# A change to a kernel

A Trainium2 kernel in raw Bass. Each change is traced through the code before it is run; then its result is given, and at the end why.

## The inputs

From the reference program:

~~~python
D_MODEL = 1024
BATCH = 1
SEQ = 256
DEPTH = 2
N_MIXERS = 2
HEAD_DIM = 64
MEM_LEN = 256
MEM_HEADS = 4
MIX_HEADS = D_MODEL // HEAD_DIM - MEM_HEADS
SWA_Q_HEADS = MIX_HEADS
SWA_KV_HEADS = MIX_HEADS // 4
WINDOW = 128
BLOCK = 128
DIFF_HEADS = MIX_HEADS // 2
DIFF_V_DIM = 2 * HEAD_DIM
N_EXPERTS = 64
TOP_K = 8
N_GROUPS = 8
TOPK_GROUPS = 4
EXPERT_HIDDEN = D_MODEL // 4
SHARED_HIDDEN = D_MODEL // 4
ROUTED_SCALE = 2.5
MOE_BLOCK = 256
DN_ALPHA = (2.0 * DEPTH) ** 0.25
DN_BETA = (8.0 * DEPTH) ** -0.25
LN_EPS = 1e-5
NEG = -1e30
kernel_name = 'hybrid_swa_sink_diffattn_memxattn_moe_deepnorm'
_drawn_inputs = setup_inputs
def setup_inputs(seed: int = 0) -> dict:
    key = jax.random.key(seed)
    ks = jax.random.split(key, 24)
    D = D_MODEL
    n_a = (DEPTH + 1) // 2
    n_b = DEPTH // 2
    sd = D ** -0.5
    nrm = lambda k, shape, scale: jax.random.normal(k, shape, jnp.float32) * scale
    qa, kva = SWA_Q_HEADS * HEAD_DIM, SWA_KV_HEADS * HEAD_DIM
    qb, vb = DIFF_HEADS * 2 * HEAD_DIM, DIFF_HEADS * DIFF_V_DIM
    mq = MEM_HEADS * HEAD_DIM
    w_in_a = jnp.concatenate([nrm(ks[0], (n_a, D, qa + kva), sd),
                              nrm(ks[1], (n_a, D, kva), sd * DN_BETA),
                              nrm(ks[2], (n_a, D, mq), sd)], axis=-1)
    w_in_b = jnp.concatenate([nrm(ks[3], (n_b, D, 2 * qb), sd),
                              nrm(ks[4], (n_b, D, vb), sd * DN_BETA),
                              nrm(ks[5], (n_b, D, mq), sd)], axis=-1)
    w_mem_kv = jnp.concatenate([nrm(ks[6], (DEPTH, D, mq), sd),
                                nrm(ks[7], (DEPTH, D, mq), sd * DN_BETA)], axis=-1)
    return {
        'x': nrm(ks[8], (BATCH, SEQ, D), 1.0),
        'mem': nrm(ks[9], (BATCH, MEM_LEN, D), 1.0),
        'w_in_a': w_in_a,
        'sinks': nrm(ks[10], (n_a, SWA_Q_HEADS), 0.5),
        'w_in_b': w_in_b,
        'lambda_qk': nrm(ks[11], (n_b, 4, HEAD_DIM), 0.1),
        'subln_g': 1.0 + nrm(ks[12], (n_b, DIFF_V_DIM), 0.02),
        'w_mem_kv': w_mem_kv,
        'w_out': nrm(ks[13], (DEPTH, D, D), sd * DN_BETA),
        'ln_g': 1.0 + nrm(ks[14], (DEPTH, 2, D), 0.02),
        'ln_b': nrm(ks[15], (DEPTH, 2, D), 0.02),
        'w_router': nrm(ks[16], (DEPTH, D, N_EXPERTS), sd),
        'router_bias': nrm(ks[17], (DEPTH, N_EXPERTS), 0.01),
        'w_gate': nrm(ks[18], (DEPTH, N_EXPERTS, D, EXPERT_HIDDEN), sd),
        'w_up': nrm(ks[19], (DEPTH, N_EXPERTS, D, EXPERT_HIDDEN), sd),
        'w_down': nrm(ks[20], (DEPTH, N_EXPERTS, EXPERT_HIDDEN, D), EXPERT_HIDDEN ** -0.5 * DN_BETA),
        'w_shared_gate': nrm(ks[21], (DEPTH, D, SHARED_HIDDEN), sd),
        'w_shared_up': nrm(ks[22], (DEPTH, D, SHARED_HIDDEN), sd),
        'w_shared_down': nrm(ks[23], (DEPTH, SHARED_HIDDEN, D), SHARED_HIDDEN ** -0.5 * DN_BETA),
    }
def setup_inputs(seed=0):
    import zlib
    import numpy as np
    out = dict(_drawn_inputs(seed))
    spreads = {}
    factors = {'sinks': 2.99, 'subln_g': 3.894}
    for name, (base, spread) in spreads.items():
        noise = np.random.default_rng([zlib.crc32(name.encode()), seed]).standard_normal(out[name].shape)
        drawn = base * np.exp(spread * noise) if base else spread * noise
        out[name] = __import__('jax').numpy.asarray(drawn.astype(out[name].dtype))
    for name, factor in factors.items():
        out[name] = (out[name] * factor).astype(out[name].dtype)
    return out
~~~

## The kernel

This version passes the check below. Parts that the changes do not touch are left out, as marked.

~~~python
import math
from contextlib import ExitStack
import numpy as np
import concourse.bass as bass
from concourse import mybir
F32 = mybir.dt.float32
BF16 = mybir.dt.bfloat16
F32R = mybir.dt.float32r
I32 = mybir.dt.int32
ALU = mybir.AluOpType
ACT = mybir.ActivationFunctionType
AX_X = mybir.AxisListType.X
P = 128
D = 1024
# ... lines 15 to 19 left out
MIX_HEADS = D // HD - MEM_HEADS
KV_HEADS = MIX_HEADS // 4
DIFF_HEADS = MIX_HEADS // 2
NE = 64
NGROUP = 8
PER_GROUP = NE // NGROUP
TOPK_GROUPS = 4
HID = D // 4
# ... lines 28 to 33 left out
KT = D // P
TT = SEQ // P
FT = HID // P
SLOTS = 64
TILE_SLOTS = SLOTS // TT
NO_SLOT = 1.0e6
RING = 4
SLOT_F32 = 3 * KT * HID
PAIRS = NE // 2
UNROLL = RING // 2
STEPS = PAIRS // UNROLL
OCTET = 8
OCT_PAIRS = OCTET // 2
OCTETS = NE // OCTET
RES_PAIR = 16
RES_STEP = RES_PAIR // UNROLL
RES_OCTET = RES_PAIR // OCT_PAIRS
# ... lines 51 to 64 left out
def build_trunk(nc, x_in, mem_in, w_in_a, sinks, w_in_b, lambda_qk, subln_g, w_mem_kv, w_out, ln_g, ln_b,
# ... lines 66 to 71 left out
        [("mem", 2 * pair + h, n, 0) for pair in range(MEM_HEADS // 2) for n in range(TT) for h in range(2)]
        + [("self", h, n, c) for h in range(DIFF_HEADS) for n in range(TT) for c in range(2)],
    ]
    def keys_of(job):
        return MEM if job[0] == "mem" else (job[2] + 1) * P
    def has_product(layer, job):
        return layer == 0 or job[0] == "mem" or job[3] == 1
    products = [[j for j, job in enumerate(jobs[l]) if has_product(l, job)] for l in range(DEPTH)]
    plan = [
# ... lines 81 to 93 stand in the diff
        for name, who, where in plan[l]:
            G[l, name] = len(readers)
            readers += who
            bank_no += where
    slot_table = [
        [("in1", 0), ("in0", 1), ("memkv", 2), ("out0", 3), ("shared", 1), ("out1", 0)],
        [("memkv", 2), ("in1", 3), ("in0", 0), ("in3", 2), ("in2", 1), ("out0", 2), ("out1", 1), ("shared", 0)],
    ]
    first_experts = [(0, 1, 2, 3), (1, 0, 3, 2)]
    downs_behind = [{"out0": (0, 1), "shared": (3,), "out1": (2,)}, {"in2": (0,), "out1": (3,), "shared": (2,)}]
# ... lines 104 to 112 left out
    assert NE % RING == 0
    with ExitStack() as ctx:
        def sb(name, shape, dt=F32):
            return ctx.enter_context(nc.sbuf_tensor(name, shape, dt))
        named = {}
        def sem(name):
            if name not in named:
                named[name] = ctx.enter_context(nc.semaphore(name))
            return named[name]
        ring = sb("ring", [P, RING, SLOT_F32])
        home = sb("home", [P, 2, KT * HID])
        x = sb("x", [P, TT, D])
        xT = sb("xT", [P, KT, SEQ])
        memT = sb("memT", [P, KT, MEM])
        acc = sb("acc", [P, TT, D])
        lnrow = sb("lnrow", [P, 2, D])
        work_at = nc.sbuf_base
        work = sb("work", [P, 9216])
        xhalf_at = nc.sbuf_base
        xhalf = sb("xhalf", [P, 2, TT, D], F32R)
        def over(name, shape, at, dt=F32):
            return nc.alloc_sbuf_tensor_at(name, shape, dt, offset=at)
        qT = work[:, 0:1536].rearrange("p (t n) -> p t n", n=SEQ)
        kT = work[:, 1536:3072].rearrange("p (t n) -> p t n", n=SEQ)
        v = work[:, 3072:4608].rearrange("p (t n) -> p t n", n=768)
        qmT = work[:, 4608:5120].rearrange("p (t n) -> p t n", n=SEQ)
        kmT = work[:, 5120:5632].rearrange("p (t n) -> p t n", n=MEM)
        vm = work[:, 5632:6144].rearrange("p (t n) -> p t n", n=MEM_HEADS * HD)
        mixT = work[:, 6144:8192].rearrange("p (t n) -> p t n", n=SEQ)
        heads = over("heads", [P, TT, 768], xhalf_at + 8192)
        memnat = over("memnat", [P, TT, D], xhalf_at + 8192)
        xg = work[:, 0:4096].rearrange("p (k s) -> p k s", k=KT)
        hidrow = work[:, 4096:4352]
        hT = [work[:, c:c + 256].rearrange("p (f s) -> p f s", f=FT) for c in (4352, 8960)]
        sg = work[:, 4608:4864]
        yhalf = over("yhalf", [P, 2, D], work_at + 4 * 5120, F32R)
# ... lines 149 to 157 stand in the diff
        prob = [scratch[:, 1028 + i * 257:1028 + (i + 1) * 257] for i in range(3)] + [work[:, 8192:8449]]
        soft = [over(f"soft{i}", [P, 256], xhalf_at + 1024 * i) for i in range(3)] + [work[:, 8450:8706]]
        softT = [over(f"softT{i}", [P, 2, P], xhalf_at + 4096 + 1024 * i) for i in range(2)]
        negmax = sb("negmax", [P, 32])
        rowsum = sb("rowsum", [P, 32])
        rden = sb("rden", [P, 32])
        ident = sb("ident", [P, P])
        ident_bf = sb("ident_bf", [P, P], BF16)
        ones = sb("ones", [P, P], BF16)
        zeros = sb("zeros", [P, 512], BF16)
        before = sb("before", [P, P], BF16)
# ... lines 169 to 174 left out
        biasrow = sb("biasrow", [P, DEPTH, NE])
        lamrow = sb("lamrow", [P, 4, HD])
        sublnrow = sb("sublnrow", [P, 2 * HD])
        lamv = sb("lamv", [P, 8])
        lamp = sb("lamp", [P, 2, HD])
        eps = sb("eps", [P, 1])
        stats = sb("stats", [P, TT, 2, 6])
        mv = sb("mv", [P, TT, 2])
        std = sb("std", [P, TT, 1])
        rstd = sb("rstd", [P, TT, 1])
        hsq, hstd, hrstd = (lamrow[:, i, 0:12] for i in range(3))
# ... lines 186 to 194 stand in the diff
        cmp2 = sb("cmp2", [P, TT, NGROUP, NGROUP])
        grank = sb("grank", [P, TT, NGROUP])
        gmask = sb("gmask", [P, TT, NGROUP])
# ... lines 198 to 204 stand in the diff
        slot_parts = sb("slot_parts", [P, 2 * TT, 3])
        gsum = sb("gsum", [P, TT])
        grec = sb("grec", [P, TT])
        rank = sb("rank", [P, TT, NE])
        cmax = sb("cmax", [P, 1])
        more = sb("more", [P, 3])
        nround = sb("nround", [P, 1])
        nround_i = sb("nround_i", [P, DEPTH], I32)
        banks = [ctx.enter_context(nc.psum_tensor(f"bank{i}", [P, 512], F32)) for i in range(8)]
        yb = banks[0:2]
# ... lines 215 to 224 stand in the diff
            return w.rearrange("(p f) n -> p f n", f=FT)
        def item_loads(it):
            l, name = it
            s = ring[:, slot_of[it], :]
            if name == "memkv" and l == 1:
                view = item_view(it, 512)
                return [(view[:, :, c:c + 256], by_row_run(w_mem_kv[l])[:, :, c:c + 256]) for c in (0, 256)]
            if name == "memkv":
                return [(s[:, 0:KT * 512].rearrange("p (k n) -> p k n", k=KT), by_row_run(w_mem_kv[l]))]
            if name == "shared":
# ... lines 235 to 249 left out
        def expert_loads(s, g, u, dn):
            n = KT * HID
            return [(s[:, 0:n].rearrange("p (k n) -> p k n", k=KT), by_row_run(g)),
                    (s[:, n:2 * n].rearrange("p (k n) -> p k n", k=KT), by_row_run(u)),
                    (s[:, 2 * n:3 * n].rearrange("p (f n) -> p f n", f=FT), by_row_pair(dn))]
        def item_view(it, n):
            return ring[:, slot_of[it], 0:KT * n].rearrange("p (k n) -> p k n", k=KT)
        def expert_view(slot):
            n = KT * HID
            s = ring[:, slot, :]
            return (s[:, 0:2 * n].rearrange("p (j k f) -> p k j f", j=2, k=KT),
                    s[:, 2 * n:3 * n].rearrange("p (f n) -> p f n", f=FT))
        def last_group(it):
            l, name = it
            return G[l, {"memkv": "vm", "in0": "q2" if l == 0 else "q5", "in1": "qm" if l == 0 else "k5", "in2": "vd", "in3": "qm",
                         "out0": "y2", "out1": "y3"}[name]]
        def resident_view(part, e):
            if part == 2:
                return x[:] if e == 0 else memT[:].rearrange("p (f j) n -> p f (j n)", f=FT)
            if part == 0:
                return home[:, e, :].rearrange("p (k n) -> p k n", k=KT)
            if e == 0:
                return lnrow[:].rearrange("p i (k n) -> p (i k) n", n=HID)
# ... lines 273 to 275 left out
        def used(sp, it):
            if it[1] == "shared":
# ... lines 278 to 285 left out
        def evacuated(eng, g):
            eng.wait_ge(sem("read_by_" + readers[g]), readers[:g + 1].count(readers[g]))
        def bank_free(pe, g):
            earlier = [o for o in range(g) if bank_no[o] == bank_no[g]]
            if earlier:
                evacuated(pe, earlier[-1])
# ... lines 292 to 295 left out
        def bank_at(g):
            return banks[bank_no[g]]
        def score_bank(s):
            return banks[4 + s % 2]
# ... lines 300 to 308 left out
        def _(sp):
# ... lines 310 to 330 left out
            def reload_down(l, units, i, b, kept=False):
                sp.wait_ge(sem(f"down_done_{l}"), 2 * units)
                for e in range(2):
                    if kept and kept_down(l, e):
                        sp.sem_inc(sem(f"down_landed{2 * b + e}_{l}"), 16)
# ... lines 336 to 346 left out
            def reload_gate(l, units, i, b, kept=False):
                sp.wait_ge(sem(f"gated_{l}"), units)
                for k in (2 * b, 2 * b + 1):
                    if kept:
                        sp.sem_inc(sem(f"gate_landed{k}_{l}"), 16)
                    else:
                        expert(l, i, k, 0)
            def reload_up(l, units, i, b, kept=False):
                sp.wait_ge(sem(f"hidden_{l}"), units)
                for k in (2 * b, 2 * b + 1):
                    if kept:
                        sp.sem_inc(sem(f"up_landed{k}_{l}"), 16)
# ... lines 359 to 366 left out
            rows = [(lamrow[:], lambda_qk[0].rearrange("(o a) b -> o a b", o=1).broadcast_to([P, 4, HD])),
                    (sublnrow[:], subln_g.broadcast_to([P, 2 * HD])),
                    (biasrow[:], router_bias.rearrange("(o a) b -> o a b", o=1).broadcast_to([P, DEPTH, NE]))]
            rows += [(wr[:, l], by_row_run(w_router[l])) for l in range(DEPTH)]
            assert len(rows) == ROWS
            def load_norm(n, extra):
                sp.wait_ge(sem(f"hidden_{n // 2}"), extra * PAIRS + (RES_PAIR + 1))
                for i, w in enumerate((ln_g, ln_b)):
                    sp.dma_start(lnrow[:, i, :], w[n // 2, n % 2:n % 2 + 1, :].broadcast_to([P, D])).then_inc(sem(f"lnrow{n}"), 16)
            extra = None
            for l in range(DEPTH):
                for k, it in enumerate(pre[l]):
                    if previous[it] is not None:
                        used(sp, previous[it])
                    elif l > 0:
                        last_user = (slot_of[it] - expert_slot0[l - 1]) % RING
                        sp.wait_ge(sem(f"down_done_{l - 1}"), extra * NE + (NE - RING + 2 * (last_user // 2) + 2))
                    load(it)
                    if l == 0 and k == RING - 1:
                        for dst, src in rows:
                            sp.dma_start(dst, src).then_inc(sem("rows"), 16)
                        for i, w in enumerate((ln_g, ln_b)):
                            sp.dma_start(lnrow[:, i, :], w[0, 0:1, :].broadcast_to([P, D])).then_inc(sem("lnrow0"), 16)
# ... lines 390 to 394 left out
                for n, k in enumerate(first_experts[l]):
# ... lines 396 to 402 left out
                    if n == 2:
# ... lines 404 to 408 left out
                        filled(sp, G[l, "xr1"] + 1)
# ... lines 410 to 417 left out
                with sp.Fori(1, RES_STEP - 1) as i:
# ... lines 419 to 426 left out
                with sp.Fori(RES_STEP, STEPS - 2) as i:
# ... lines 428 to 438 left out
                with sp.If(extra > 0):
                    with sp.Fori(0, extra) as r:
# ... lines 441 to 443 left out
                        for e in range(2):
                            sp.sem_inc(sem(f"down_rest{e}_{l}"), 16)
                        reload(l, before + 2, 0, 1)
                        reload_down(l, before + 1, 0, 0)
                        with sp.Fori(1, RES_STEP) as i:
# ... lines 449 to 456 left out
                        with sp.Fori(RES_STEP + 1, STEPS) as i:
# ... lines 458 to 465 left out
            for t in range(TT - 1):
                sp.wait_ge(sem("normed"), 2 * TT * DEPTH - TT + t + 1)
                store(t, slice(0, D))
            sp.wait_ge(sem("half_normed"), 1)
            store(TT - 1, slice(0, D // 2))
            sp.wait_ge(sem("normed"), 2 * TT * DEPTH)
            store(TT - 1, slice(D // 2, D))
            sp.wait_ge(sem("out"), 16 * (TT + 1))
        @block.gpsimd
        def _(pool):
# ... lines 476 to 482 left out
            step(pool.memset(ident[:], 0.0))
            step(pool.affine_select(out=ident[:], in_=ident[:], compare_op=ALU.not_equal, fill=1.0, base=0,
                                    pattern=[[-1, P]], channel_multiplier=1))
            step(pool.tensor_copy(ident_bf[:], ident[:]))
# ... lines 487 to 553 left out
        def _(pe):
            pe.wait_ge(sem("const"), IDENT)
            def turn_rows(src, g, t, half):
                bank_free(pe, g)
                for k in range(4):
                    last = pe.transpose(bank_at(g)[:, k * P:(k + 1) * P], src[:, t, 4 * half + k:D:KT], ident[:])
# ... lines 560 to 572 left out
            for l in range(DEPTH):
                def tiles(name, w, c0, moving, first, last, n=2):
                    g = G[l, name]
                    if first == 0:
                        bank_free(pe, g)
                    for u in range(first, last):
# ... lines 579 to 583 left out
                def memory_keys(first, last):
                    tiles("km", item_view((l, "memkv"), 512), 0, memT, first, last)
                def memory_values(first, last):
                    g = G[l, "vm"]
                    if first == 0:
                        bank_free(pe, g)
                    for u in range(first, last):
# ... lines 591 to 617 left out
                if l == 0:
# ... lines 619 to 622 left out
                    for n in range(4):
                        evacuated(pe, G[l, "x"] + n)
# ... lines 625 to 639 left out
                    for name in ("k0", "k1", "v", "q0"):
                        evacuated(pe, G[0, name])
                else:
# ... lines 643 to 649 left out
                    for n in range(4):
                        evacuated(pe, G[1, "x"] + n)
# ... lines 652 to 656 left out
                    for name in ("km", "vm", "qm"):
                        evacuated(pe, G[1, name])
                def filler_0(i):
# ... lines 660 to 681 left out
                    elif i == 8:
                        landed(pe, (0, "memkv"))
                        for n in range(4):
                            evacuated(pe, G[0, "mem"] + n)
# ... lines 686 to 766 left out
                def scores(pair):
                    if l == 0 and pair[0] in (8, 16):
                        evacuated(pe, G[0, "q1" if pair[0] == 8 else "q2"])
                    elif l == 0 and pair[0] == 24:
                        evacuated(pe, G[0, "qm"])
                        evacuated(pe, G[0, "km"])
                    elif l == 1 and pair[0] in (8, 16, 24, 28):
                        tile = {8: "0", 16: "1", 24: "4", 28: "5"}[pair[0]]
                        evacuated(pe, G[1, "k" + tile])
                        evacuated(pe, G[1, "q" + tile])
# ... lines 777 to 789 left out
                def turn(j):
# ... lines 791 to 796 left out
                    for t in range(keys_of(jobs[l][j]) // P):
                        last = pe.transpose(banks[6 + m % 2][:, t * P:(t + 1) * P], soft[s % NBUF][:, t * P:(t + 1) * P], ident[:])
                    last.then_inc(sem("turning"), 1)
                def values(pair):
                    if l == 0 and pair[0] == 24:
                        evacuated(pe, G[0, "vm"])
                    elif l == 1 and pair[0] in (8, 10, 20, 22):
                        evacuated(pe, G[1, {8: "va", 10: "vb", 20: "vc", 22: "vd"}[pair[0]]])
# ... lines 805 to 810 left out
                    for t in range(nt):
                        for i, j in enumerate(pair):
                            kind, h, n, c = jobs[l][j]
                            bank, probs = banks[2 + (m0 + i) % 2], softT[(m0 + i) % 2][:, t, :]
# ... lines 815 to 843 left out
                else:
                    g = G[l, "heads"]
                    def turn_heads(n):
                        bank_free(pe, g + n)
                        for c in range(4):
                            h, t = (4 * n + c) // 2, c % 2
                            pe.wait_ge(sem("heads_normed"), 4 * n + c + 1)
                            last = pe.transpose(bank_at(g + n)[:, c * P:(c + 1) * P], heads[:, t, h * P:(h + 1) * P], ident[:])
# ... lines 852 to 856 left out
                    for n in range(2):
                        evacuated(pe, g + n)
# ... lines 859 to 862 left out
                    evacuated(pe, g + 2)
# ... lines 864 to 869 left out
                it = (l, "shared")
                wgu = expert_view(slot_of[it])[0]
                def shared_part(t, j, ks=range(KT)):
                    for k in ks:
                        last = pe.matmul(shared_gu[t][j], xT[:, k, t * P:(t + 1) * P], wgu[:, k, j, :],
                                         start=(k == 0), stop=(k == KT - 1))
                    return last
                def logits(t):
# ... lines 878 to 893 stand in the diff
                def open_sum(n):
                    pe.matmul(sums[n][:], zeros[:, 0:P], zeros[:], start=True, stop=False)
                bank_free(pe, G[l, "logit"])
                if l == 0:
# ... lines 898 to 907 stand in the diff
                shared_part(1, 0).then_inc(sem(f"shared_gated_{l}"), 1)
                shared_part(1, 1, range(2))
                pe.wait_ge(sem("const"), CONSTS)
                pe.wait_ge(sem("chosen"), l + 1)
                g = G[l, "rank"]
                bank_free(pe, g)
                bank = bank_at(g)
                both = chosen[:].rearrange("p t e -> p (t e)")
# ... lines 916 to 930 stand in the diff
                    return sem(f"{name}_{l}")
                def chunk_out(O, c):
                    pe.wait_ge(s_(("xg_act", "xg_dve")[c % 2]), 4 * O + c // 2 + 2)
                def gather(O, backs, bank_of_chunk=gather_bank):
                    pe.wait_ge(s_("hot8_ready"), O + 1)
                    for k in range(KT):
# ... lines 937 to 944 stand in the diff
                            pe.wait_ge(s_("back_ready"), backs + 1)
                            pe.wait_ge(s_("gcol_ready"), backs + 1)
                        for t in range(TT):
                            last = product(banks[bank_of_chunk[k]][:, t * 256:(t + 1) * 256],
                                           [(xhalf[:, part, t, k * P:(k + 1) * P], hot8[:, t, :]) for part in range(2)])
                        last.then_inc(s_("gathered"), 1)
                def turn_back(U, e, b):
                    pe.wait_ge(s_("hot_ready"), U + 1)
# ... lines 953 to 955 left out
                    product(banks[1][:, 128:140], [(hots, gparts[:, :, bass.ds(e, 2), :].rearrange("p t e i -> p t (e i)"))])
                    pe.transpose(banks[1][:, 0:64].bitcast(BF16), hots, ident_bf[:]).then_inc(s_("hot_used"), 1)
                def slots_of(e, t=None):
                    first, n = (e * SLOTS, SLOTS) if t is None else (e * SLOTS + t * TILE_SLOTS, TILE_SLOTS)
                    return slice(first, first + n)
                def rows_of(t, e=None):
                    first, n = (t * 2 * TILE_SLOTS, 2 * TILE_SLOTS) if e is None else ((2 * t + e) * TILE_SLOTS, TILE_SLOTS)
                    return slice(first, first + n)
                def gate(U, O, j, rs, kept, first):
# ... lines 965 to 972 left out
                    for k in range(KT):
                        if j == 0 and k == 0 and first:
# ... lines 975 to 977 left out
                        for e in range(2):
                            last = pe.matmul(gate_bank[slots_of(e), 0:HID], xg[:, k, slots_of(2 * j + e)], w[e][:, k, :],
                                             start=(k == 0), stop=(k == KT - 1))
                    last.then_inc(s_("gated"), 1)
                def up(U, j, rs, kept):
# ... lines 983 to 991 left out
                    for k in range(KT):
                        for e in range(2):
                            last = pe.matmul(up_bank[slots_of(e), 0:HID], xg[:, k, slots_of(2 * j + e)], w[e][:, k, :],
                                             start=(k == 0), stop=(k == KT - 1))
                    last.then_inc(s_("hidden"), 1)
                def turn_h(U):
                    pe.wait_ge(s_("h_ready"), U + 1)
                    for f in range(FT):
                        last = pe.transpose(hT_bank[:, f * P:(f + 1) * P], hidrow[:, f:HID:FT], ident[:])
                    last.then_inc(s_("h_turned"), 1)
                def down(U, b, rs, gathers, turned, kept, rest=None):
# ... lines 1003 to 1011 left out
                    for half in range(2):
                        if half == 0:
                            pe.wait_ge(s_("xg_act"), 4 * gathers + 1)
                        else:
                            if rest is not None:
# ... lines 1017 to 1021 left out
                        for f in range(FT):
                            for t in range(TT):
                                for e in range(2):
                                    last = pe.matmul(yb[half][rows_of(t, e), :], hT[b][:, f, slots_of(e, t)],
                                                     w[e][:, f, half * 512:half * 512 + 512], start=(f == 0), stop=(f == FT - 1))
# ... lines 1027 to 1030 left out
                            last = pe.matmul(sums[2 * t + half][:], back[b][rows_of(t), :],
                                             yhalf[rows_of(t), n, half * 512:half * 512 + 512], start=False, stop=False)
                    return last
                def scatter(U, b):
                    pe.wait_ge(s_("y_parted"), 2 * U + 2)
                    for half in range(2):
                        scatter_half(half, b)
                def unit(r, o, j, place=2, last=False, kept=False, kept_before=False, shared=None):
                    O = r * OCTETS + o
                    U = O * OCT_PAIRS + j
                    b = j % 2
                    rs = 2 * O + j // 2
                    gate(U, O, j, rs, kept, place == 0)
                    if last:
                        scatter(U - 2, j - 2)
                        down(U - 1, 1 - b, 2 * O + (j - 1) // 2, O + 1, U + 1, False)
                        up(U, j, rs, kept)
                        scatter(U - 1, j - 1)
                        turn_h(U)
                        down(U, b, rs, O + 1, U + 1, False, rest=r)
                        return
                    up(U, j, rs, kept)
                    if place > 1:
# ... lines 1054 to 1061 stand in the diff
                    if place > 0:
                        down(U - 1, 1 - b, 2 * O + (j - 1) // 2, O + 1 + ahead, U + 2, kept_before)
                pe.wait_ge(sem("xlo"), TT * (l + 1))
                with pe.Fori(0, rounds) as r:
                    gather(r * OCTETS, None, first_gather_bank)
                    chunk_out(r * OCTETS, 5)
                    pe.wait_ge(s_("gates_set"), 1)
                    turn_back(r * PAIRS, 0, 0)
                    for j in range(OCT_PAIRS):
                        unit(r, 0, j, place=j)
                    with pe.Fori(1, RES_OCTET) as o:
                        for j in range(OCT_PAIRS):
                            unit(r, o, j)
                    for j in range(OCT_PAIRS):
                        unit(r, RES_OCTET, j, shared=j, kept=(j == 0), kept_before=(j == 1))
                    with pe.Fori(RES_OCTET + 1, OCTETS - 1) as o:
                        for j in range(OCT_PAIRS):
                            unit(r, o, j)
                    for j in range(OCT_PAIRS):
                        unit(r, OCTETS - 1, j, last=(j == OCT_PAIRS - 1))
                    for half in range(2):
                        pe.wait_ge(s_("y_parted"), r * (2 * PAIRS) + (2 * PAIRS - 1 + half))
                        scatter_half(half, OCT_PAIRS - 1)
# ... lines 1085 to 1100 left out
        def _(act):
            read = sem("read_by_A")
            def load_norm(n):
                for i, w in enumerate((ln_g, ln_b)):
                    act.dma_start(lnrow[:, i, :], w[n // 2, n % 2:n % 2 + 1, :].broadcast_to([P, D]))\
# ... lines 1106 to 1109 left out
            def copy(dst, src):
                return act.activation(dst, src, ACT.Copy)
# ... lines 1112 to 1117 left out
            for l in range(DEPTH):
# ... lines 1119 to 1169 left out
                def turned(j):
# ... lines 1171 to 1177 left out
                    copy(softT[m % 2][:, 0:nt, :], banks[6 + m % 2][:, 0:nt * P].rearrange("p (t n) -> p t n", n=P))\
                        .then_inc(sem("turned"), 1)
                def head_out(j):
# ... lines 1181 to 1185 left out
                    bank = banks[2 + m % 2]
# ... lines 1187 to 1220 left out
                norm_std(2 * l, 0)
                x_high(0)
                turned_x(0, 0)
                turned_x(0, 1)
                norm_std(2 * l, 1)
                x_high(1)
                g = G[l, "logit"]
                filled(act, g)
                act.activation(rsc[:], bank_of(g, TT, NE), ACT.Exp, scale=-1.0).then_inc(read, 1)
# ... lines 1230 to 1239 stand in the diff
                    act.wait_ge(s_("gated"), U + 1)
                    act.activation(sg, gate_bank[:, 0:HID], ACT.Silu).then_inc(s_("silu"), 1)
                def hT_out(U, b):
                    act.wait_ge(s_("h_turned"), U + 1)
                    copy(hT[b], hT_bank.rearrange("p (f s) -> p f s", f=FT)).then_inc(s_("hT_ready"), 1)
                def y_out(U, j):
                    act.wait_ge(s_("gcol_ready"), U + 2)
                    for half in range(2):
                        act.wait_ge(s_("down_done"), 2 * U + half + 1)
                        act.activation(yhalf[:, 0, half * 512:half * 512 + 512], yb[half][:], ACT.Copy, scale=gcol[:, j:j + 1])\
                           .then_inc(s_("y_first"), 1)
                def gathered(O, bank_of_chunk=gather_bank):
                    for k in range(0, KT, 2):
                        act.wait_ge(s_("gathered"), KT * O + k + 2)
                        copy(by_expert(xg[:, k, :]), by_tile(banks[bank_of_chunk[k]])).then_inc(s_("xg_act"), 1)
# ... lines 1255 to 1261 stand in the diff
                    if last:
                        y_out(U - 1, (j - 1) % OCT_PAIRS)
                        hT_out(U, j % 2)
                        y_out(U, j)
# ... lines 1266 to 1271 stand in the diff
                        y_out(U - 1, (j - 1) % OCT_PAIRS)
# ... lines 1273 to 1278 stand in the diff
                    gathered(r * OCTETS, first_gather_bank)
# ... lines 1280 to 1286 stand in the diff
                        unit(r, OCTETS - 1, j, last=(j == OCT_PAIRS - 1))
                act.wait_ge(sem("x_summed"), l + 1)
                act.activation(passed, x[:, 1, :], ACT.Copy, scale=-1.0 / D, accum_out=mv[:, 1, 0:1]).then_inc(sem("mean_less"), 1)
                norm_std(2 * l + 1, 0)
                act.wait_ge(sem("mean_less"), l + 1)
                act.activation(passed, x[:, 1, :], ACT.Square, bias=mv[:, 1, 0:1], accum_out=mv[:, 1, 1:2]).then_inc(sem("stats"), 1)
                act.wait_ge(sem("stats"), TT * (2 * l + 1) + 2)
                act.activation(std[:, 1, :], mv[:, 1, 1:2], ACT.Sqrt, scale=1.0 / D, bias=eps[:]).then_inc(sem("std"), 1)
# ... lines 1295 to 1298 left out
        def _(dve):
# ... lines 1300 to 1306 left out
            def copy(dst, src):
                return dve.tensor_copy(dst, src)
# ... lines 1309 to 1312 left out
            def norm(n, src, t, less=False):
# ... lines 1314 to 1322 left out
                for i in range(parts):
                    cols = slice(i * D // parts, (i + 1) * D // parts)
# ... lines 1325 to 1329 left out
            for l in range(DEPTH):
# ... lines 1331 to 1433 left out
                for n in range(4):
# ... lines 1435 to 1440 left out
                    evacuated(dve, g)
# ... lines 1442 to 1449 left out
                for n in range(2):
                    g = G[l, "xr1"] + n
# ... lines 1452 to 1454 left out
                dve.sem_inc(sem(f"shared_rest_{l}"), 1)
                dve.sem_inc(sem(f"gcol_ready_{l}"), 1)
                dve.sem_inc(sem(f"xg_dve_{l}"), 1)
                dve.sem_inc(sem(f"hot_used_{l}"), 2)
                dve.sem_inc(sem(f"gathered_{l}"), 1)
                if l == 0:
                    dve.wait_ge(sem("rows"), ROWS * 16)
                evacuated(dve, G[l, "logit"])
                link(dve.tensor_scalar(aff[:], rsc[:], 1.0, None, ALU.add))
                link(dve.reciprocal(aff[:], aff[:]))
                link(dve.tensor_tensor(sel[:], aff[:], biasrow[:, l:l + 1, :].broadcast_to([P, TT, NE]), ALU.add))
                for t in range(TT):
                    for n in range(NGROUP):
                        last = dve.max(top2[:, t, n, :], sel[:, t, n * PER_GROUP:(n + 1) * PER_GROUP])
# ... lines 1469 to 1482 left out
                grouped = sel[:].rearrange("p t (g e) -> p t g e", g=NGROUP)
                link(dve.tensor_tensor(grouped, grouped, to_members(gmask[:]), ALU.mult))
                link(dve.tensor_tensor(grouped, grouped, to_members(goff[:]), ALU.add))
                for t in range(TT):
                    last = dve.max(top8[:, t, :], sel[:, t, :])
                link(last)
                for t in range(TT):
                    last = dve.match_replace(rsc[:, t, :], top8[:, t, :], sel[:, t, :], -2.0 * BIG)
                link(last)
                dve.tensor_tensor(chosen[:], rsc[:], sel[:], ALU.not_equal).then_inc(sem("chosen"), 1)
                def shared_hidden(t):
                    dve.wait_ge(sem(f"shared_silu_{l}"), t + 1)
                    dve.wait_ge(sem(f"shared_gu_{l}"), t + 1)
                    dve.tensor_tensor(hsrow[:, t, :], sgs[:, t, :], shared_gu[t][1], ALU.mult)\
                       .then_inc(sem(f"shared_h_{l}"), 1)
                def s_(name):
                    return sem(f"{name}_{l}")
                def equal(dst, slots, e, n, r):
# ... lines 1501 to 1503 left out
                    ranks = rank[:, :, bass.ds(e, n)].rearrange("p t (e o) -> p t e o", o=1).broadcast_to(shape)
# ... lines 1505 to 1513 left out
                g = G[l, "rank"]
                filled(dve, g)
                link(dve.scalar_tensor_tensor(out=rank[:], in0=bank_of(g, TT, NE), scalar=1.0, in1=chosen[:], op0=ALU.add, op1=ALU.mult))
                one_hot8(0, 0, 0)
                link(dve.tensor_reduce(cmax[:], bank_at(g)[:, TT * NE:2 * TT * NE], AX_X, ALU.max))
# ... lines 1519 to 1521 left out
                evacuated(dve, g)
# ... lines 1523 to 1526 left out
                link(dve.tensor_tensor(gate[:], aff[:], chosen[:], ALU.mult))
                link(dve.tensor_reduce(gsum[:], gate[:], AX_X, ALU.add))
                link(dve.reciprocal(grec[:], gsum[:]))
                for t in range(TT):
                    last = dve.tensor_scalar(gate[:, t, :], gate[:, t, :], grec[:, t:t + 1], ROUTED_SCALE, ALU.mult, ALU.mult)
                link(last)
                gp = [gparts[:, :, :, i] for i in range(3)]
                link(copy(gp[0], gate[:]))
                link(dve.tensor_tensor(gate[:], gate[:], gp[0], ALU.subtract))
                link(copy(gp[1], gate[:]))
                dve.tensor_tensor(gp[2], gate[:], gp[1], ALU.subtract).then_inc(s_("gates_set"), 1)
                dve.wait_ge(sem(f"routed_{l}"), 1)
                rounds = dve.value_load(nround_i[0:1, l:l + 1], min_val=0, max_val=3) + 1
                def gathered(O, bank_of_chunk=gather_bank):
                    for k in range(1, KT, 2):
                        dve.wait_ge(s_("gathered"), KT * O + k + 2)
                        copy(by_expert(xg[:, k, :]), by_tile(banks[bank_of_chunk[k]])).then_inc(s_("xg_dve"), 1)
                def slot_gates(U, j):
                    dve.wait_ge(s_("back_ready"), U + 2)
                    dve.scalar_tensor_tensor(out=slot_parts[:].rearrange("p b i -> p (b i)"), in0=banks[1][:, 128:140], scalar=1.0,
                                             in1=own_block[:].rearrange("p b i -> p (b i)"), op0=ALU.mult, op1=ALU.mult,
                                             accum_out=gcol[:, j:j + 1]).then_inc(s_("gcol_ready"), 1)
                def hidden(U):
                    dve.wait_ge(s_("silu"), U + 1)
                    dve.wait_ge(s_("hidden"), U + 1)
                    dve.tensor_tensor(hidrow, sg, up_bank[:, 0:HID], ALU.mult).then_inc(s_("h_ready"), 1)
# ... lines 1553 to 1555 left out
                        part = slice(half * 512, half * 512 + 512)
                        dve.wait_ge(s_("y_first"), 2 * U + half + 1)
                        dve.scalar_tensor_tensor(out=yhalf[:, 1, part], in0=yb[half][:], scalar=gcol[:, j:j + 1],
                                                 in1=yhalf[:, 0, part].bitcast(F32), op0=ALU.mult, op1=ALU.subtract)\
                           .then_inc(s_("y_parted"), 1)
                def unit(r, o, j, first=False, last=False):
                    O = r * OCTETS + o
                    U = O * OCT_PAIRS + j
                    b = j % 2
# ... lines 1565 to 1571 stand in the diff
                        y_out(U, j)
                        return
                    one_hot(U + 1, OCTET * o + 2 * j + 2, 1 - b, r)
                    hidden(U)
                    slot_gates(U + 1, (j + 1) % OCT_PAIRS)
                    if j == 0 and not last_octet:
                        one_hot8(O + 1, OCTET * o + OCTET, r)
                    if j == OCT_PAIRS - 1:
                        gathered(O + 1)
                    if not first:
                        y_out(U - 1, (j - 1) % OCT_PAIRS)
                with dve.Fori(0, rounds) as r:
                    last_octet = False
                    gathered(r * OCTETS, first_gather_bank)
                    slot_gates(r * PAIRS, 0)
                    for j in range(OCT_PAIRS):
                        unit(r, 0, j, first=(j == 0))
                    with dve.Fori(1, OCTETS - 1) as o:
                        for j in range(OCT_PAIRS):
                            unit(r, o, j)
                    last_octet = True
                    for j in range(OCT_PAIRS):
                        unit(r, OCTETS - 1, j, last=(j == OCT_PAIRS - 1))
# ... lines 1595 to 1610 left out
def kernel(**inputs):
# ... lines 1612 to 1619 left out
    out = nc.dram_tensor("out_x", (1, SEQ, D), F32, kind="ExternalOutput").ap()
# ... lines 1621 to 1623 left out
~~~

## The check

Each version is built for the chip and then run in the instruction-level simulator with its race detector on. The run must end, and the outputs must be finite and agree with the reference within bounds. A version can fail by a data race, a semaphore race, a deadlock, NaN or inf, wrong values, a read of memory that it has not written, or a refusal by the build. The simulator fills memory that was never written with NaN and refuses most reads of bytes that still belong to an earlier tile.

## Change 1, to the kernel above

~~~diff
--- before.py
+++ after.py
@@ -81,13 +81,13 @@
         [("x", "DADA", (0, 1, 2, 3)), ("k0", "A", (0,)), ("k1", "D", (1,)), ("v", "D", (2,)), ("q0", "A", (3,)),
          ("q1", "D", (0,)), ("q2", "A", (1,)), ("mem", "DADA", (0, 1, 0, 1)), ("qm", "A", (0,)), ("km", "D", (1,)), ("vm", "A", (0,)),
          ("y0", "D", (1,)), ("y1", "D", (0,)), ("y2", "D", (4,)), ("xr0", "AA", (2, 3)), ("y3", "D", (5,)),
-         ("xr1", "DD", (0, 1)), ("logit", "A", (2,)), ("rank", "D", (3,))],
+         ("xr1", "DD", (0, 1)), ("logit", "A", (2,)), ("rank", "D", (2,))],
         [("km", "D", (0,)), ("x", "DADA", (2, 3, 4, 5)), ("vm", "A", (1,)), ("k0", "D", (0,)), ("qm", "A", (2,)),
          ("q0", "A", (1,)), ("k1", "D", (0,)), ("va", "A", (1,)), ("vb", "D", (0,)), ("q1", "A", (1,)),
          ("k4", "D", (0,)), ("q4", "A", (1,)), ("vc", "D", (0,)), ("vd", "A", (1,)), ("k5", "D", (0,)), ("q5", "A", (1,)),
          ("heads", "DAD", (2, 6, 3)),
          ("y0", "D", (0,)), ("y1", "D", (1,)), ("y2", "D", (4,)), ("xr0", "AA", (2, 3)), ("y3", "D", (5,)),
-         ("xr1", "DD", (0, 1)), ("logit", "A", (2,)), ("rank", "D", (3,))],
+         ("xr1", "DD", (0, 1)), ("logit", "A", (2,)), ("rank", "D", (2,))],
     ]
     G, readers, bank_no = {}, "", []
     for l in range(DEPTH):
@@ -149,9 +149,8 @@
         hot8 = over("hot8", [P, TT, OCTET * TILE_SLOTS], work_at + 4 * 7168, F32R)
         back = [over(f"back{i}", [P, P], work_at + 4 * (8192 + P * i), F32R) for i in range(OCT_PAIRS)]
         hot_tile = [over(f"hot_tile{i}", [P, TT, 2 * TILE_SLOTS], work_at + 4 * (8704 + 64 * i), BF16) for i in range(2)]
-        hsT = work[:, 7680:8192].rearrange("p (f n) -> p f n", f=FT)
         sgs = work[:, 5120:5632].rearrange("p (t n) -> p t n", t=TT)
-        hsrow = work[:, 5632:6144].rearrange("p (t n) -> p t n", t=TT)
+        hsrow = work[:, 7680:8192].rearrange("p (t n) -> p t n", t=TT)
         shared_wd = acc[:]
         scratch = acc[:].rearrange("p t n -> p (t n)")
         score = [scratch[:, i * 257:(i + 1) * 257] for i in range(NBUF)]
@@ -186,9 +185,9 @@
         square = work[:, 8706:8834]
         passed = work[:, 5120:6144]
         wr = sb("wr", [P, DEPTH, KT, NE])
-        rsc = sb("rsc", [P, TT, NE])
-        aff = sb("aff", [P, TT, NE])
-        sel = sb("sel", [P, TT, NE])
+        route = sb("route", [P, 4, TT, NE])
+        rsc, aff, sel, gate = (route[:, i] for i in range(4))
+        hsT = route[:].rearrange("p (f i) t e -> p f (i t e)", f=FT)
         top2 = sb("top2", [P, TT, NGROUP, 8])
         gsc = sb("gsc", [P, TT, NGROUP])
         cmp1 = sb("cmp1", [P, TT, NGROUP, NGROUP])
@@ -198,7 +197,6 @@
         goff = sb("goff", [P, TT, NGROUP])
         top8 = sb("top8", [P, TT, 8])
         chosen = sb("chosen", [P, TT, NE], BF16)
-        gate = sb("gate", [P, TT, NE])
         gparts = sb("gparts", [P, TT, NE, 3], BF16)
         gcol = sb("gcol", [P, OCT_PAIRS])
         own_block = sb("own_block", [P, 2 * TT, 3])
@@ -215,10 +213,10 @@
         sums = banks[4:8]
         up_bank, gate_bank = banks[2], banks[3]
         gather_bank = (0, 1, 2, 0, 1, 2, 0, 2)
-        first_gather_bank = (0, 1, 2, 3, 0, 1, 2, 0)
+        first_gather_bank = (0, 2, 1, 3, 0, 1, 2, 0)
         hT_bank = up_bank[:, HID:HID + FT * P]
-        shared_gu = ((banks[4][:, 0:HID], banks[4][:, HID:2 * HID]), (banks[6][:, 0:HID], banks[2][:, 0:HID]))
-        shared_hT = (banks[5], banks[1])
+        shared_gu = ((banks[3][:, 0:HID], banks[3][:, HID:2 * HID]), (banks[0][:, 0:HID], banks[1][:, 0:HID]))
+        shared_hT = gate_bank[:, HID:HID + FT * P]
         def by_row_run(w):
             return w.rearrange("(p k) n -> p k n", k=KT)
         def by_row_pair(w):
@@ -878,16 +876,17 @@
                     for n in range(2):
                         evacuated(pe, G[l, f"xr{t}"] + n)
                     return product(bank_at(G[l, "logit"])[:, t * NE:(t + 1) * NE], rows(xT, t, wr[:, l], 0, NE))
-                def shared_turn(t):
-                    pe.wait_ge(sem(f"shared_h_{l}"), t + 1)
+                def shared_turn(t, r):
+                    pe.wait_ge(sem(f"shared_h_{l}"), TT)
+                    pe.wait_ge(sem(f"shared_rest_{l}"), r + 1)
+                    pe.wait_ge(sem(f"shared_hT_{l}"), r * TT + (t + 1))
                     for f in range(FT):
-                        last = pe.transpose(shared_hT[t][:, f * P:(f + 1) * P], hsrow[:, t, f:HID:FT], ident[:])
+                        last = pe.transpose(shared_hT[:, f * P:(f + 1) * P], hsrow[:, t, f:HID:FT], ident[:])
                     last.then_inc(sem(f"shared_turned_{l}"), 1)
                 def shared_down(q, r):
                     t, half = q // 2, q % 2
                     pe.wait_ge(sem(f"shared_wd_landed_{l}"), 16)
-                    pe.wait_ge(sem(f"shared_hT_{l}"), t + 1)
-                    pe.wait_ge(sem(f"shared_rest_{l}"), r + 1)
+                    pe.wait_ge(sem(f"shared_hT_{l}"), r * TT + (t + 2))
                     for f in range(FT):
                         pe.matmul(sums[q][:], hsT[:, f, t * P:(t + 1) * P], shared_wd[:, f, half * 512:half * 512 + 512],
                                   start=False, stop=False)
@@ -898,10 +897,15 @@
                     pe.wait_ge(sem("rows"), ROWS * 16)
                 logits(0)
                 landed(pe, it)
+                shared_part(0, 0, range(KT - 2))
                 evacuated(pe, G[l, "y2"])
-                shared_part(0, 0, range(KT - 2))
+                open_sum(0)
+                open_sum(2)
                 turn_x(l, "xr1", 4 * l, 1, 0)
                 shared_part(0, 0, range(KT - 2, KT))
+                evacuated(pe, G[l, "y3"])
+                open_sum(1)
+                open_sum(3)
                 logits(1).then_inc(sem("group"), 1)
                 shared_part(0, 1).then_inc(sem(f"shared_gu_{l}"), 1)
                 evacuated(pe, G[l, "logit"])
@@ -916,15 +920,6 @@
                 product(bank[:, 0:TT * NE], [(before[:], both)])
                 product(bank[:, TT * NE:2 * TT * NE], [(ones[:], both)]).then_inc(sem("group"), 1)
                 shared_part(1, 1, range(2, KT)).then_inc(sem(f"shared_gu_{l}"), 1)
-                open_sum(3)
-                shared_turn(0)
-                pe.wait_ge(sem(f"shared_h_{l}"), 1)
-                open_sum(0)
-                shared_turn(1)
-                pe.wait_ge(sem(f"shared_silu_{l}"), 2)
-                open_sum(2)
-                pe.wait_ge(sem(f"shared_hT_{l}"), 1)
-                open_sum(1)
                 pe.wait_ge(sem(f"routed_{l}"), 1)
                 rounds = pe.value_load(nround_i[0:1, l:l + 1], min_val=0, max_val=3) + 1
                 def s_(name):
@@ -937,8 +932,10 @@
                         earlier = [c for c in range(k) if bank_of_chunk[c] == bank_of_chunk[k]]
                         if earlier:
                             chunk_out(O, earlier[-1])
-                        if k == 1:
-                            pe.wait_ge(sem(f"shared_hT_{l}"), TT)
+                        if backs is None and k == 0:
+                            pe.wait_ge(sem(f"shared_silu_{l}"), TT)
+                        if backs is None and k == 2:
+                            pe.wait_ge(sem(f"shared_h_{l}"), TT)
                         if k == 2 and backs is not None:
                             pe.wait_ge(s_("hT_ready"), backs)
                         if k == 1 and backs is not None:
@@ -1054,8 +1051,10 @@
                         scatter(U - 2, (j - 2) % OCT_PAIRS)
                     turn_back(U + 1, OCTET * o + 2 * j + 2, 1 - b)
                     turn_h(U)
-                    if shared is not None:
-                        shared_down(shared, r)
+                    if shared in (0, 1):
+                        shared_turn(shared, r)
+                    for q in ((), (0,), (1, 2), (3,))[shared or 0]:
+                        shared_down(q, r)
                     ahead = j == OCT_PAIRS - 1
                     if ahead:
                         gather(O + 1, U + 2)
@@ -1230,10 +1229,9 @@
                 for t in range(TT):
                     act.wait_ge(sem((f"shared_gu_{l}", f"shared_gated_{l}")[t]), 1)
                     act.activation(sgs[:, t, :], shared_gu[t][0], ACT.Silu).then_inc(sem(f"shared_silu_{l}"), 1)
-                for t in range(TT):
-                    act.wait_ge(sem(f"shared_turned_{l}"), t + 1)
-                    copy(hsT[:, :, t * P:(t + 1) * P], shared_hT[t][:, 0:FT * P].rearrange("p (f s) -> p f s", f=FT))\
-                        .then_inc(sem(f"shared_hT_{l}"), 1)
+                def shared_out(t, r):
+                    act.wait_ge(sem(f"shared_turned_{l}"), r * TT + (t + 1))
+                    copy(hsT[:, :, t * P:(t + 1) * P], shared_hT.rearrange("p (f s) -> p f s", f=FT)).then_inc(sem(f"shared_hT_{l}"), 1)
                 def s_(name):
                     return sem(f"{name}_{l}")
                 def silu(U):
@@ -1255,7 +1253,7 @@
                 def back_out(U, b):
                     act.wait_ge(s_("hot_used"), U + 3)
                     copy(back[b][:], banks[1][:, 0:64].bitcast(BF16)).then_inc(s_("back_ready"), 1)
-                def unit(r, o, j, first=False, last=False):
+                def unit(r, o, j, first=False, last=False, shared=None):
                     O = r * OCTETS + o
                     U = O * OCT_PAIRS + j
                     silu(U)
@@ -1266,6 +1264,8 @@
                         return
                     back_out(U + 1, (j + 1) % OCT_PAIRS)
                     hT_out(U, j % 2)
+                    if shared in (0, 1):
+                        shared_out(shared, r)
                     if j == OCT_PAIRS - 1:
                         gathered(O + 1)
                     if not first:
@@ -1273,6 +1273,7 @@
                 act.sem_inc(s_("xg_act"), 1)
                 act.sem_inc(s_("back_ready"), 1)
                 act.sem_inc(s_("hT_ready"), 1)
+                act.sem_inc(s_("shared_hT"), 1)
                 act.wait_ge(s_("routed"), 1)
                 rounds = act.value_load(nround_i[0:1, l:l + 1], min_val=0, max_val=3) + 1
                 with act.Fori(0, rounds) as r:
@@ -1280,7 +1281,12 @@
                     back_out(r * PAIRS, 0)
                     for j in range(OCT_PAIRS):
                         unit(r, 0, j, first=(j == 0))
-                    with act.Fori(1, OCTETS - 1) as o:
+                    with act.Fori(1, RES_OCTET) as o:
+                        for j in range(OCT_PAIRS):
+                            unit(r, o, j)
+                    for j in range(OCT_PAIRS):
+                        unit(r, RES_OCTET, j, shared=j)
+                    with act.Fori(RES_OCTET + 1, OCTETS - 1) as o:
                         for j in range(OCT_PAIRS):
                             unit(r, o, j)
                     for j in range(OCT_PAIRS):
@@ -1565,7 +1571,7 @@
                     if last:
                         y_out(U - 1, (j - 1) % OCT_PAIRS)
                         hidden(U)
-                        dve.memset(hsT, 0.0).then_inc(s_("shared_rest"), 1)
+                        dve.memset(hsrow, 0.0).then_inc(s_("shared_rest"), 1)
                         dve.tensor_scalar(slot_no[:], slot_no[:], float(TILE_SLOTS), None, ALU.add).then_inc(s_("slots_set"), 1)
                         one_hot8(O + 1, 0, r + 1)
                         one_hot(U + 1, 0, 0, r + 1)
~~~

### Trace

1. The hunks in order.
- `rank` moves from PSUM bank 3 to bank 2.
- `hsrow` moves to `work[:, 7680:8192]`; the old `hsT` view goes.
- `rsc`, `aff`, `sel`, `gate` become quarters of `route`, and `hsT` is a view of all of `route`.
- `first_gather_bank` swaps chunks 1 and 2. `shared_gu` moves to bank 3 (tile 0) and banks 0 and 1 (tile 1). `shared_hT` becomes columns 256:512 of bank 3.
- `shared_turn` takes a round and waits on `shared_h`, `shared_rest` and `shared_hT`; `shared_down` waits on `shared_hT` at `r * TT + (t + 2)`.
- The four `open_sum` calls move ahead of `logits(1)`; the old block of turns and waits goes.
- `gather` gets waits on `shared_silu` and `shared_h`. PE `unit` calls `shared_turn` for j = 0, 1 and shared downs q = (), 0, (1,2), 3.
- ACT gets `shared_out`, an initial `shared_hT` increment, and a split loop with octet 4 unrolled.
- DVE clears `hsrow` instead of `hsT`.

2. Does `hsrow` meet a live buffer? `hot8` holds 2·8·32 = 512 words, 7168:7680. `back` starts at 8192, and `yhalf` is 5120:7168. The overlap is the tail of `mixT` (6144:8192), whose PE readers produce y0..y3; DVE reads y3 before the tile 1 normalisation that leads to `shared_hidden`. No conflict there.

3. Is `hsT` over the router tensors safe? The view is [128, 2, 256], 512 words, exactly `route`. ACT first writes it in octet RES_OCTET = 16/4 = 4. The printed last users of `gate`, `aff` and `sel` are the DVE lines up to `gates_set`, and PE waits `pe.wait_ge(s_("gates_set"), 1)` before the units. The next layer's `rsc` write follows the whole expert loop. The overlay holds on the printed lines.

4. Do the new counts work? Initially `shared_hT` = 1. Round 0: turn(0) needs 1, `shared_out(0)` makes 2, turn(1) needs 2, down(0) needs 2, `shared_out(1)` makes 3, downs 2 and 3 need 3. Round 1 starts at 3: turn(0) needs 2·1+1 = 3. `shared_turned` reaches 1, 2, 3, 4 against `r * TT + (t + 1)`. `shared_rest` needs r+1: one initial increment plus one per DVE round. Every wait has its increment.

5. Banks before the loop. `shared_part(0, 0)` writes bank 3 after `logits(0)`, which waits for both xr0 chunks (banks 2, 3). Part (0,1) starts bank 3 again only after part (0,0) has stopped, so the cleared bits hurt no open group. Parts (1,0) and (1,1) use banks 0 and 1 after `logits(1)`, which waits for xr1. `rank` waits for `logit` by `bank_free`. In the first gather, chunk 0 (bank 0) waits `shared_silu` 2, chunk 1 (bank 2) follows `routed`, which needs `cmax` read from bank 2, and chunk 2 (bank 1) waits `shared_h` 2, which also covers bank 3 for chunk 3. These orders are present.

6. Do the moved `open_sum` calls have their inputs? Banks 4 and 5 follow y2 and y3. Banks 6 and 7 belonged to attention work that precedes y2. But `open_sum` reads `zeros`, and in layer 0 it now stands above `pe.wait_ge(sem("const"), CONSTS)`. The only earlier printed constant wait on PE is `pe.wait_ge(sem("const"), IDENT)`. The writer of `zeros` and the value of IDENT are left out; so are possible ACT or DVE waits on `const` that would order it through xr0. This stays a risk, not a finding.

7. Who orders bank 3 in octet 4? For j = 0, U = 16, PE runs gate(16), up(16), turn_back, turn_h(16). `turn_h` waits `h_ready` 17, so `silu(16)` has left bank 3. `shared_turn(0, 0)` then writes bank 3 columns 256:512 safely, and the transposes clear no unfinished gate group.

8. After that, PE issues `down(15, ...)`, then gate(17), which writes `gate_bank[slots_of(e), 0:HID]`: bank 3, all partitions. ACT meanwhile runs `hT_out(16)`, then `shared_out(0, 0)`, reading bank 3 columns 256:512. Which wait puts gate(17) behind that read? The printed `shared_hT` ≥ 2 wait is in `shared_turn(1, 0)`, after gate(17) and up(17).

9. Could an earlier wait imply it? ACT's order is silu(16), back_out(17), hT_out(16), shared_out(0), y_out(15). `down(15)` waits for `hT_ready` at 15 + 2 = 17, which is `hT_out(15)`: too early. `xg_act` comes from the earlier gather. The `y_first` of unit 15 follows `shared_out`, but its result `y_parted` is needed at `scatter(15)`, which unit 17 issues after up(17). Lines 965 to 972 and 1003 to 1021 are left out, but the diff leaves them unchanged, and no printed caller passes them the new semaphore.

10. The same recurs for j = 1: `shared_turn(1)`, then `shared_down(0)` at `shared_hT` ≥ 2, then gate(18) on bank 3. The read in `shared_out(1)` is first awaited at ≥ 3 by `shared_down(1)`, `down` excepted, after gate(18).

11. Are disjoint columns enough? The Trainium skill's PSUM page says two engines on one bank and quadrant collide even at disjoint columns, and asks for guarding by bank. Both accesses span the same quadrants. The kernel itself follows that: `slot_gates` waits `back_ready` though it reads bank 1 columns 128:140 beside ACT's 0:64. In time, `down(15)` holds 16 wide matmuls between the turn and gate(17), so an actual overlap may be rare; it is not an order.

12. Other places. `hsrow` is cleared in the last unit after `y_out(U - 1)`, which chains back past the PE turns of octet 4. The `shared or 0` index gives no downs for None. The ACT and PE loops both cover octets 0, 1–3, 4, 5–6, 7.

13. Weighing: values, counts and overlays hold. Two orderings are missing on the printed lines: bank 3 between `shared_out` and the next `gate`, and, in layer 0, `zeros` before the CONSTS wait. Both are races; the second would be met first if no unseen wait closes it, the first is the better grounded. The expected outcome is a data race, with a pass possible if unseen waits or the spacing by `down` cover both.

Verdict before the run: it fails with a data race (chance of passing: 37 in 100).

### Result

The version failed with a data race.

~~~text
PsumBankConflict: PSUM bank conflict (core 0): PE WRITE(bank3) and the earlier Activation READ(bank3) both use PSUM bank 3, partitions 0-31, and nothing orders them: the earlier instruction is Activation instruction #223 and engine PE is only synchronized with Activation instructions through #221.
Prior Instruction I-7755 : ACT Activation wait:S[shared_turned_0]>=R[Activation_tmp_7752] out=[dt.float32@route_set:[[512, 128], [256, 2], [1, 128]]] in=[dt.float32@bank3_set+256:[[512, 128], [1, 256]], 0, 1, 0] func=ActivationFunctionType.Copy  update:S[shared_hT_0]++1
Current Instruction I-3083 :  PE Matmult wait:S[gate_landed3_0]>=R[PE_tmp_2949] out=[dt.float32@bank3_set:[[512, 64], [1, 256]]] in=[dt.float32@ring_set:[[24576, 128], [1, 256]], dt.float32@work_set+128:[[9216, 128], [1, 64]]] start_tensor_calc=True stop_tensor_calc=False tile_size=(128, 64) tile_position=(0, 0) 
~~~

## Trying a fix

Step 8 found this fault: the earlier read of `bank3_set+256` is `shared_out(0, 0)`, Activation instruction #223, while the Matmult waiting on `gate_landed3_0` is the next `gate`, and PE is synchronized only through #221. Step 10's j = 1 repeat needs the same order.

~~~diff
--- before.py
+++ after.py
@@ -1061,4 +1061,6 @@
                     if place > 0:
                         down(U - 1, 1 - b, 2 * O + (j - 1) // 2, O + 1 + ahead, U + 2, kept_before)
+                    if shared in (0, 1):
+                        pe.wait_ge(s_("shared_hT"), r * TT + (shared + 2))
                 pe.wait_ge(sem("xlo"), TT * (l + 1))
                 with pe.Fori(0, rounds) as r:
~~~

PE now waits for `shared_hT` 2 after `down(15)` and 3 after `down(16)`, plus `r * TT`, before the next `gate`. ACT reaches both increments before `y_out`, needing only turns already issued, so no circular wait arises. The count is reached in every round and layer, and the next increment always follows a later PE turn. Left-out waits or a later race in the moved buffers remain the main risk. Chance of passing: 77 in 100.

The patched version passed the check.

The run confirms the order for both copies; no chip ran it. The patch cures the fault and gives up the overlap of the copies with the PE work behind each wait, which begins with `gate(17)` and `gate(18)`. The forecast's "ACT reaches both increments before `y_out`" holds only unit by unit: each copy precedes the `y_out` call of its own unit, but `shared_out(1, 0)` follows `y_out(15)`. So "needing only turns already issued" is false for the second increment: `y_out(15)` needs `down(15)`, which is issued before the second wait.

## Why change 1 failed

The rule is the one in the Trainium skill's PSUM page: two engines on one bank and quadrant need an order, even at disjoint columns. Before the change, a wait on `shared_hT` stood ahead of the next write to each copied bank: at 1 before `open_sum(1)` for bank 5, and at `TT` before chunk 1 of the gather for bank 1. On a chip, accesses that coincide give an error and wrong reads; whether these two overlap in time there is not run.

The trace in hindsight. The trace's verdict was right. Steps 8 and 11 decided it: `gate(17)` is issued before any wait for `shared_out(0, 0)`, and disjoint columns of a bank do not help. Step 10's second instance has the same form, though the message reports only the first; the patched version covers it with the wait at the end of unit 1 of the octet, where `shared` is 1.

Step 6's doubt about `zeros`, counted as a second race in step 13, rested on left-out lines; the patched version leaves `open_sum` as it was and passed, so the check finds no fault there. Steps 8 and 9 also leaned on unprinted lines of `gate` and `down`; the message settles that no wait in them reaches the copy. Step 9 counts lines 1012 to 1016 of `down` as left out, though they are printed; the wait there is the one on `xg_act`, which does not reach the copy either. One detail of step 10 is false: `shared_down(1)` has t = 1 // 2 = 0 and waits for 2, so in the failing version the wait for 3 stands in `shared_down(2)`; both follow `gate(18)`, so the conclusion holds. Step 13 is wrong to let the spacing by `down` count towards a pass: the 16 matmuls of `down(15)` stood between the turn and `gate(17)`, and the message still reports that nothing orders the two accesses.

To carry over. When a change moves a PSUM result into unused columns of a bank, check that every access to that bank by an engine other than the copying one, in the same quadrants, is ordered before or after the copy out, whichever columns it touches.
